# A change to a kernel

A Trainium2 kernel in Tile. Each change is traced through the code before it is run; then its result is given, and at the end why.

## The inputs

From the reference program:

~~~python
D_MODEL = 1024
BATCH = 1
SEQ = 256
DEPTH = 2
RNN_WIDTH = 1024
RNN_BLOCKS = 16
RNN_CONV = 4
LRU_C = 8.0
NSA_HEADS = 16
NSA_KV_HEADS = 4
HEAD_DIM = 64
GQA_REP = NSA_HEADS // NSA_KV_HEADS
CMP_BLOCK = 32
CMP_STRIDE = 16
CMP_HIDDEN = 128
SLC_BLOCK = 64
SLC_TOPK = 4
WINDOW = 256
Q_CHUNK = 64
FORCE_BONUS = 1.0e4
ROPE_THETA = 500000.0
ROPE_DIM = HEAD_DIM // 4
SC_WIDTH = D_MODEL
SC_CONV = 3
D_FF = 2816
FFN_CONV = 3
EPS = 1e-6
NEG = -1e30
AB_SPLITS = (RNN_WIDTH, RNN_WIDTH, NSA_HEADS * HEAD_DIM) + (NSA_KV_HEADS * HEAD_DIM,) * 6 + (3 * NSA_HEADS,)
AB_IN = sum(AB_SPLITS)
AB_MIX = RNN_WIDTH + NSA_HEADS * HEAD_DIM
GRID_W = 64
CTX_LEN = 256
MIX_W = D_MODEL
POOL_W = MIX_W // 2
POOL_GROUPS = 4
POOL_WINDOWS = (2, 4, 8, 16)
POOL_GC = POOL_W // POOL_GROUPS
MLA_HEADS = 8
QK_NOPE = 64
QK_ROPE = 32
V_HEAD = 64
Q_LORA = D_MODEL // 4
KV_LORA = D_MODEL // 4
IN_W = POOL_W + Q_LORA + KV_LORA + QK_ROPE
ROPE_AXIS = QK_ROPE // 2
ROPE_BASE = 10000.0
Q_BLOCK = 128
def setup_inputs(seed=0):
    out = dict(first_inputs(seed))
    for name, value in second_inputs(seed + 1).items():
        if name != "x":
            out[name + "_2"] = value
    return out
def setup_inputs(seed=0):
    import zlib
    import numpy as np
    out = dict(_drawn_inputs(seed))
    spreads = {}
    factors = {'norm_ffn_post': 3.023,
     'lru_b_r': 8.0,
     'lru_b_i': 6.581,
     'cmp_pe_k': 8.0,
     'cmp_pe_v': 7.321,
     'sc_conv_b': 5.784,
     'ffn_conv_b': 3.211,
     'ctx_2': 8.0,
     'c_ctx_2': 8.0,
     'ada_b_2': 3.625,
     'pool_scale_2': 50.67,
     'q_norm_2': 8.0,
     'q_up_2': 8.0,
     'kv_norm_2': 8.0,
     'kv_up_2': 5.479,
     'hy_conv_b_2': 8.0,
     'hy_fb1_2': 6.082,
     'hy_fb2_2': 5.454,
     'hy_fb3_2': 3.773,
     'hy_freq_2': 8.0}
    for name, (base, spread) in spreads.items():
        noise = np.random.default_rng([zlib.crc32(name.encode()), seed]).standard_normal(out[name].shape)
        drawn = base * np.exp(spread * noise) if base else spread * noise
        out[name] = __import__('jax').numpy.asarray(drawn.astype(out[name].dtype))
    for name, factor in factors.items():
        out[name] = (out[name] * factor).astype(out[name].dtype)
    return out
~~~

## The kernel

This version passes the check below. Parts that the changes do not touch are left out, as marked.

~~~python
import math
from contextlib import ExitStack, contextmanager, nullcontext
import numpy as np
import concourse.bass as bass
import concourse.bacc as bacc
import concourse.tile as tile
from concourse import mybir
from concourse.bass_utils import run_bass_kernel_spmd
F32 = mybir.dt.float32
F32R = mybir.dt.float32r
BF16 = mybir.dt.bfloat16
I32 = mybir.dt.int32
# ... lines 13 to 16 left out
T = 256
D = 1024
# ... lines 19 to 22 left out
TAIL = 4
# ... lines 24 to 29 stand in the diff
SPIN = {}
WIDE = {'mla': 1}
WSPLIT = {'ab': 2, 'ffn0': 2, 'sc': 2, 'mla': 1, 'ffn2': 2}
PIN = ()
EPIN = (mybir.EngineType.Activation, )
FFB = [(512 * i, 512) for i in range(5)] + [(2560, 256)]
NEG = -1.0e30
def shape_constants():
# ... lines 38 to 40 left out
    inv = (500000.0 ** (-np.arange(8) / 8.0)).astype(f)
# ... lines 42 to 59 left out
    inv = (10000.0 ** (-np.arange(0, 16, 2) / 16.0)).astype(f)
# ... lines 61 to 68 left out
    k["k_mc"], k["k_ms"], k["k_mrot"] = c.astype(f), s.astype(f), rot.astype(f)
    band = np.zeros((4, T, T))
    for g, win in enumerate((2, 4, 8, 16)):
        for q in range(T):
            lo, hi = max(q - win // 2, 0), min(q + win // 2, T)
# ... lines 74 to 90 stand in the diff
    ba = (bands * wa).astype(f).astype(np.float64)
    k["k_z"] = np.ascontiguousarray(np.concatenate([tt, np.cos(ba), -np.sin(ba)], axis=-1).astype(f).T)
    deltas = np.abs(np.linspace(math.log(1e-2) / 1.5, math.log(1e-2) / 0.3, D, dtype=f))
    dec = np.exp((-tt * deltas[None, :]).astype(f).astype(np.float64))
    r = np.zeros((128, 128 + 128 + 64 + 8))
# ... lines 96 to 109 left out
class Unit:
    def __init__(self, src, shape, pieces=(), run=None, weight=1, also=None, fine=False):
        self.src = src if isinstance(src, list) else [(slice(0, 128), src)]
        self.shape, self.pieces, self.run, self.weight, self.also, self.fine = shape, pieces, run, weight, also, fine
        self.v = self.home = None
class Kern:
    def __init__(self, ctx, tc, a):
        self.ctx, self.tc, self.nc, self.a = ctx, tc, tc.nc, a
# ... lines 118 to 124 left out
        self.ring = P("ring", 1)
        self.free = [(self.ring, f"u{i}") for i in range(RING)]
        self.more, self.upto, self.out = [], 0, []
        self.spl = P("spl", 1)
# ... lines 129 to 132 left out
        self.rows = D_("rows", 4)
        self.accp = D_("accp", 2)
        self.t8 = D_("t8", 1)
        self.sm = D_("sm", 2)
        self.vecs = D_("vecs", 4)
# ... lines 138 to 143 stand in the diff
        self.eps6 = self.const.tile([128, 1], F32, name="eps6")
# ... lines 145 to 147 left out
    def nm(self, s):
        self.n += 1
        return f"{s}{self.n}"
    def dma(self, out, src, eng=None):
# ... lines 152 to 155 left out
    def cload(self, name, shape, src=None, pool=None, eng=0):
        t = (pool or self.const).tile(shape, F32, name=self.nm(name))
        self.dma(t, self.a[name] if src is None else src, self.nc.scalar if eng == 0 else eng)
        return t
    def ps(self):
        return self.psp.tile([128, 512], F32, tag="ps", name=self.nm("ps"))
# ... lines 162 to 177 left out
    def in_order(self, *engines, behind=True):
        bb = self.nc.cur_bb.bb.instructions
        n = len(bb)
        yield
        bb, E = self.nc.cur_bb.bb.instructions, mybir.EngineType
        for e in engines or (E.PE, E.Activation, E.DVE):
            prev = next((i for i in reversed(bb[:n]) if i.engine == e), None) if behind else None
            for i in bb[n:]:
                if i.engine == e:
                    if prev is not None:
                        self.tc.add_manual_dep(i, prev.name, mybir.DependencyInfo(mybir.DependencyClass.NoSync, mybir.DependencyReason.DATA), reason="order")
                    prev = i
    def pinned(self, what):
        return self.in_order(mybir.EngineType.Activation, mybir.EngineType.DVE) if what in PIN else nullcontext()
    def add(self, units, mods=(), lo=0.08, hi=0.85):
        mods, at = list(mods), 0.0
# ... lines 194 to 200 left out
    def start(self):
        for i, u in enumerate(self.stream):
            u.at = i
            if u.run is not None or not u.pieces:
                self.order.append((u, None, True))
# ... lines 206 to 214 stand in the diff
            slots = self.more if self.more and self.nl < self.upto else self.free
# ... lines 216 to 236 left out
    def freed(self, u=None):
        slots, slot = (u or self.out.pop(0)).home
        slots.append(slot)
        self.load()
    def widen_split(self, stack, n, upto):
        pool = stack.enter_context(self.tc.tile_pool(name=self.nm("wides"), bufs=1, reuse_waits="tile"))
        self.smore, self.supto = [(pool, f"x{i}") for i in range(n)], upto
        self.ahead()
    def widen_tail(self):
        n, upto = self.tail
        if n:
            self.widen_split(self.stage, n, upto)
    def ahead(self, split=True, most=10 ** 6):
        while self.ns < len(self.order) and most and self.ns != self.limit:
            u, p, last = self.order[self.ns]
            if u.v is None:
                return
            if u.run is not None:
                self.mods(1)
                continue
            elif p is not None:
                slots = self.smore if self.smore and u.at < self.supto else self.sfree
                if not split or not slots:
                    return
                view, shape = p
                slot = slots.pop(0)
                with self.pinned("split"):
                    op = self.split(view(u.v), shape, *slot)
                op.home = slots, slot
                most -= 1
                self.order[self.ns] = (u, op, last)
                if last:
                    self.freed(u)
            self.ns += 1
# ... lines 271 to 276 left out
    def mods(self, n):
        while n and self.ns < len(self.order) and self.order[self.ns][0].run is not None and self.order[self.ns][0].v is not None:
            u = self.order[self.ns][0]
            with self.pinned("mods"):
                u.run(u.v)
# ... lines 282 to 287 stand in the diff
            self.nt += 1
        assert self.nt < self.ns
        op = self.order[self.nt][1]
        self.order[self.nt] = None
# ... lines 292 to 295 left out
        for _ in range(n):
# ... lines 297 to 301 left out
        for _ in range(n):
# ... lines 303 to 305 left out
    def raw(self):
# ... lines 307 to 314 left out
    def blk(self, w, c0, n, how="T"):
# ... lines 316 to 318 left out
        view = {"T": lambda v: v.rearrange("p j (q c) -> p j q c", c=128),
                "N": lambda v: v}[how]
        shape = [jp, n] if how == "N" else [jp, q, 128]
        return [Unit(wv[:, j:j + jn, c0:c0 + n], [jn, n], [(lambda v, b=b: view(v[:, b:b + jp, :]), shape) for b in (0, jp)])
                for j in range(0, 8, jn)]
    def rowu(self, w):
        pc = [(lambda v, i=i: v[:, i, :], [D]) for i in range(2)]
        return [Unit(w[:, i:i + 2, :], [2, D], pc) for i in range(0, w.shape[1], 2)]
    def chunk(self, w, c, vecs, fin, bias=None, mul=None, pool=None, fast=False):
# ... lines 328 to 338 stand in the diff
                            nc.vector.tensor_scalar(acc, v[:, j, :], sc, None, op0=ALU.mult)
                        elif fast and j0 + j == 7:
                            for sl in (slice(0, 512), slice(512, 1024)):
# ... lines 342 to 348 stand in the diff
                    self.fin.append((len(vecs), lambda: fin(*st.pop("acc"), *([st["g"]] if bias is not None else []))))
            return go
        def also():
            st["b"] = self.vecs.tile([128, D], F32, tag="brow", name=self.nm("b"), bufs=1)[0:1]
# ... lines 353 to 357 left out
    def flush(self, keep=0):
        while sum(n for n, _ in self.fin) > keep:
            self.fin.pop(0)[1]()
    def acc_cols(self, acc, bias, name, fast=False, then=lambda t, sl: None):
# ... lines 362 to 374 left out
        for h, ps in enumerate(self.transposed(acc)):
# ... lines 376 to 389 left out
        return bass.AP(tensor=src1d.tensor, offset=src1d.offset, ap=[[0, 128], [1, D]])
    def rowb(self, src1d, pool=None, tag="row", **kw):
        t = (pool or self.rows).tile([128, D], F32, tag=tag, name=self.nm("row"), **kw)
        self.nc.scalar.dma_start(t, self.bcast(src1d))
        return t
    def params(self, *items, func=None, eng=None):
        n = sum(s.shape[0] for it in items for s in it[1:])
        rows = self.vecs.tile([128, 128], F32, tag="prow", name=self.nm("prow"))[:n]
        group, r = {"rows": rows, "n": n, "func": func}, 0
        for name, *srcs in items:
            r0 = r
            for src in srcs:
                self.dma(rows[r:r + src.shape[0], :], src, eng)
                r += src.shape[0]
            self.par[name] = (group, r0, r - r0)
    def col(self, name):
        group, r, n = self.par[name]
        if "cols" not in group:
            ps = self.ps()
            self.nc.tensor.matmul(ps[:, :group["n"]], group["rows"], self.ident[:group["n"], :group["n"]], start=True, stop=True)
            group["cols"] = t = self.const.tile([128, group["n"]], F32, name=self.nm("pcol"))
            if group["func"] is None:
                self.nc.vector.tensor_copy(t, ps[:, :group["n"]])
            else:
                self.nc.scalar.activation(t, ps[:, :group["n"]], group["func"])
        return group["cols"][:, r:r + n]
    def preload(self, func):
        t = self.tn(1)
        self.tc.keep_in_program_order(self.nc.scalar.activation(t, self.eps6, func))
# ... lines 419 to 424 left out
        acc = self.tn(1)
# ... lines 426 to 443 left out
        fs = [self.sm.tile([128, 4, 128], F32, tag="pn", name=self.nm("hf")) for _ in range(2)]
# ... lines 445 to 468 left out
        o = self.sm.tile([128, D], F32, tag="xn", name=self.nm("xn"))
# ... lines 470 to 475 left out
    def defer(self, *steps):
        self.later.append(list(steps))
# ... lines 478 to 486 left out
    def drain(self):
        while self.later:
            self.step()
    def halves(self, ops, n, hT, pss):
        jp = 8 // len(ops)
        def go(m, ks):
            for k in ks:
                for j in range(jp):
                    jj = k * jp + j
                    self.mm(pss[m][:, :n], hT.v(lambda t: t[:, jj, m * 128:(m + 1) * 128]), ops[k].v(lambda t: t[:, j]), jj == 0, jj == 7)
# ... lines 497 to 511 left out
        rows = []
        for m, _ in enumerate(self.halves(ops, n, hT, pss)):
            r = self.sm.tile([128, 512], F32, tag="pn", name=self.nm("r"))[:, :n]
# ... lines 515 to 538 left out
        for i, ps in enumerate(pss):
# ... lines 540 to 553 left out
    def out_rows(self, acts, pss, first, last, tail=0):
        def go(i, m, act, w, hs=(0, 1)):
            for h in hs:
                self.mm(pss[m][h], act.v(lambda t: t[:, m * 128:(m + 1) * 128]), w.v(lambda t: t[:, h * 512:(h + 1) * 512]),
                        first and i == 0, last and i == len(acts) - 1)
        n = len(acts) - tail
        for i, w in enumerate(self.pieces(n)):
            act = acts[i]()
            for m in range(2):
                go(i, m, act, w)
        if tail:
            ws = [self.take() for _ in range(tail)]
            ops = [acts[n + i]() for i in range(tail)]
            with self.in_order(mybir.EngineType.PE):
                for m in range(2):
                    for h in range(2):
                        for i in range(tail):
                            go(n + i, m, ops[i], ws[i], (h,))
# ... lines 572 to 576 left out
                    t = self.sm.tile([128, 2, 2, T], F32R, tag="xn", name=self.nm("act"))
# ... lines 578 to 584 left out
    def post_rms(self, xs, pss, G, norm=True):
        nc = self.nc
        hs = [slice(0, 512), slice(512, 1024)]
# ... lines 588 to 603 left out
                o = self.sm.tile([128, D], F32, tag="xn", name=self.nm("xn"))
# ... lines 605 to 662 left out
    def ffn(self, hT, sp, conv, early=None):
        nc = self.nc
        acc = None
        nb = len(FFB)
        S = [{} for _ in FFB]
# ... lines 668 to 679 left out
                y = self.sm.tile([128, 2, T], F32, tag="pn", name=self.nm("cv"))
# ... lines 681 to 735 left out
        cw, cb = self.col("sc_conv_w").rearrange("p (k q) -> p k q", k=3), self.col("sc_conv_b")
# ... lines 737 to 756 left out
        for k, ev in enumerate((ev_cg, ev_v, ev_bg)):
# ... lines 758 to 761 left out
        acc = self.acc4()
        self.widen_tail()
        self.out_rows([lambda q=q: Op(h=yh[:, q, :], l=yl[:, q, :]) for q in range(8)], acc, True, True, TAIL)
        return acc
    def rope_T(self, out, raw, rot, C, S, n, w, b0=0):
        nc = self.nc
        ps = self.ps()
# ... lines 769 to 771 left out
        pv = ps[pr, :n * w].rearrange("p (n t) -> p n t", n=n)
        cb = C[:, None, :].to_broadcast([p, n, w])
        sb = S[:, None, :].to_broadcast([p, n, w])
        t = self.sm.tile([128, 512], F32, tag="pn", name=self.nm("rp"))
        tv = t[pr, :n * w].rearrange("p (n t) -> p n t", n=n)
        nc.vector.tensor_tensor(tv, pv, sb, op=ALU.mult)
        nc.vector.tensor_tensor(out, raw, cb, op=ALU.mult)
# ... lines 779 to 797 left out
        def first():
            self.params(("lru", *lru))
# ... lines 800 to 832 left out
        self.half = sp.tile([128, 16], F32, name="lhalf")
        nc.vector.tensor_scalar(self.half, pc[:, 40:56], 0.5, None, op0=ALU.mult)
        return pc, r, bd
    def mixer_ab(self, hT, sp, lru_stack, lp):
# ... lines 837 to 842 left out
        gates = sp.tile([128, 2, 48], F32, name="gates")
# ... lines 844 to 891 left out
        cp = cst.enter_context(tc.tile_pool(name=self.nm("cmp"), bufs=1))
        perow, w2 = self.cmpc
        C, S, rot = self.abc
        def compress(which, ps):
            kc2 = cp.tile([128, 5, 128], F32, tag="kc2", name=self.nm("kc2"), bufs=2)
            hid = cp.tile([128, 121], F32, tag="hid", name=self.nm("hid"))
# ... lines 898 to 945 left out
        def kpair(br):
            def ev(q0, n, ps):
                raw = self.sm.tile([128, 2, T], F32, tag="xn", name=self.nm("kraw"))
# ... lines 949 to 967 left out
        nc.vector.tensor_scalar(gates, gates, 0.5, 0.5, op0=ALU.mult, op1=ALU.add)
# ... lines 969 to 971 left out
            g = self.sm.tile([128, 512], F32, tag="pn", name=self.nm("g"))
# ... lines 973 to 978 left out
        self.drain()
        cst.close()
# ... lines 981 to 992 stand in the diff
        cm = sp.tile([128, 2, 15], F32, name="cm")
# ... lines 994 to 996 left out
        mkf = self.sm.tile([128, 128], F32, tag="diag", name="mkf", bufs=1)
# ... lines 998 to 1003 left out
    def compressed(self, m, p, qT, kcmp, gates):
        nc = self.nc
        cm, co, _, _ = self.masks
        mx, sm = self.tn(16), self.tn(16)
        bc = lambda t: t[:, :, None].to_broadcast([128, 16, 15])
        ps = self.ps()
# ... lines 1010 to 1015 left out
        nc.vector.tensor_reduce(sm, p, axis=AX.X, op=ALU.add)
# ... lines 1017 to 1019 left out
        nc.vector.tensor_tensor(p, p, bc(sm), op=ALU.mult)
    def nsa(self, qr, kk, vv, pc, vcmp, gates):
        nc, a = self.nc, self.a
        _, _, mk, idb = self.masks
        with self.tc.tile_pool(name=self.nm("nsa"), bufs=1) as ap:
# ... lines 1025 to 1027 left out
            def where(h):
                i, s, g = h // 2, h % 2, h // 4
                return i, s, g, kk[(g + s) % 2][s * 64:s * 64 + 64, g // 2]
# ... lines 1031 to 1050 left out
            def transposes(n):
                i, s, g, _ = where(n)
# ... lines 1053 to 1061 left out
                t = self.sm.tile([128, 2, 384], F32, tag="xn", name=self.nm("pT"))
# ... lines 1063 to 1069 left out
            def values(n):
                i, s, g, _ = where(n)
# ... lines 1072 to 1079 left out
                    nc.tensor.matmul(o[:, 128:256], v[:, 1, :], t[:, b, 256:384], start=False, stop=b == 1)
# ... lines 1081 to 1089 stand in the diff
                    transposes(n - 1)
# ... lines 1091 to 1158 left out
        x = self.sm.tile([128, 2, 256], F32, tag="pn", name=self.nm("lat"))
# ... lines 1160 to 1201 left out
        def first():
            self.flush()
            self.ctxT = self.to_hT(cx, md["A_c"], md["B_c"])
# ... lines 1205 to 1208 left out
    def pool_mla(self, hT, sp):
        nc, a = self.nc, self.a
        kT, kvT, ku = self.kT, self.kvT, self.ku
        C, S, rot = self.mc
        yT = sp.tile([128, 8, T], F32, name="yT")
        qlT = self.sm.tile([128, 2, T], F32, tag="xn", name="qlT")
        pn = self.sm.tile([128, 2, 512], F32, tag="xn", name="pn")
# ... lines 1216 to 1241 left out
            d = self.sm.tile([128, 512], F32, tag="pn", name=self.nm("d"))
# ... lines 1243 to 1273 left out
            t = self.sm.tile([128, 4, T], F32, tag="xn", name=self.nm("pT"))
# ... lines 1275 to 1299 left out
        for _ in range(4):
# ... lines 1301 to 1305 left out
        acc = self.acc4()
        self.out_rows(self.pair_ops(yT, 8), acc, True, True, TAIL)
        return acc
    def hy_units(self):
# ... lines 1310 to 1316 stand in the diff
            rows += self.rowu(wo[q0 * 128:(q0 + 4) * 128, :].rearrange("(q p) n -> p q n", p=128))
        return x1 + v + raw + x0 + rows
# ... lines 1319 to 1341 stand in the diff
            y = self.sm.tile([128, 512], F32, tag="pn", name=self.nm("hc"))
            for e in range(n):
                p, o = ps[:, e * T:(e + 1) * T], y[:, e * T:(e + 1) * T]
                q = 8 * sec + q0 + e
                nc.scalar.activation(o, p, AF.Identity, bias=cb[:, q:q + 1], scale=cw[:, 1, q:q + 1])
# ... lines 1347 to 1351 left out
        def ev_x1(q0, n, ps):
            nc.scalar.copy(vx[:, q0:q0 + n, :], pairs(conv(1, q0, n, ps), n))
        def ev_v(q0, n, ps):
            v = vx[:, q0:q0 + n, :]
            nc.vector.tensor_tensor(v, v, pairs(conv(2, q0, n, ps), n), op=ALU.mult)
        def ev_x0(q0, n, ps):
# ... lines 1358 to 1381 stand in the diff
            hs[h] = [self.sm.tile([128, 2, 512], F32, tag="xn", name=self.nm("hs")) for _ in range(2)]
            for m in range(2):
                s, d = hs[h][0][:, m, :], hs[h][1][:, m, :]
# ... lines 1385 to 1392 stand in the diff
                nc.vector.tensor_tensor(t, pss[1], dec[:, m, cs], op=ALU.mult)
                if m == 0:
                    nc.vector.memset(t[0:1, :], 0.0)
                nc.vector.tensor_tensor(d, s, t, op=ALU.subtract)
                nc.vector.tensor_tensor(s, s, t, op=ALU.add)
        def spectrum_k(h):
            K[h] = k = sp.tile([128, 5, 512], F32, tag="K", name=self.nm("K"))
# ... lines 1400 to 1430 stand in the diff
                nc.vector.tensor_tensor(y[:, f, :], pr, kr, op=ALU.mult)
                nc.vector.tensor_tensor(y[:, f, :], y[:, f, :], t, op=ALU.subtract)
                t = self.sm.tile([128, 512], F32, tag="pn", name=self.nm("pn"))
                nc.vector.tensor_tensor(t, pr, ki, op=ALU.mult)
# ... lines 1435 to 1467 stand in the diff
        acts = self.pair_ops(vx, 8)
        self.out_rows(acts[:4], acc, True, False)
        inverse(1)
        for _ in range(3):
            self.freed()
# ... lines 1473 to 1490 left out
    def moe(self, xs, md, gb, post):
# ... lines 1492 to 1494 left out
        one = self.ctx.enter_context(tc.tile_pool(name="mone", bufs=1, side="right", reuse_waits="tile"))
        kc = self.cload("k_moe", [128, 328], pool=one)
        slots, eids = kc[:, 0:128], kc[:, 320:328]
# ... lines 1498 to 1506 left out
        ps = self.ps()
# ... lines 1508 to 1516 left out
            t = self.sm.tile([128, 8, 128], F32, tag="xn", name=self.nm("zT"))
# ... lines 1518 to 1524 left out
        def route(m, pl):
# ... lines 1526 to 1542 left out
            def gates():
# ... lines 1544 to 1553 left out
        with self.in_order():
# ... lines 1555 to 1563 left out
            gates = [route(0, l0)]
            l1 = logits(1, b1)
            self.preload(AF.Exp)
            if post:
                self.done(TAIL, False)
            self.ahead(most=3)
            gates.append(route(1, l1))
# ... lines 1571 to 1592 stand in the diff
            nc.vector.tensor_scalar(over, ps[:, 0:8], 128.5, None, op0=ALU.is_gt)
            gt = f32(one, [8, 8], "gt")
            nc.vector.tensor_tensor(gt, over[:, None, :].to_broadcast([128, 8, 8]), below, op=ALU.mult)
            nc.vector.tensor_reduce(ork, gt, axis=AX.X, op=ALU.add)
# ... lines 1597 to 1603 stand in the diff
                    for m in range(2):
                        nc.vector.tensor_tensor(tmp, src[:, m, :], oh, op=ALU.mult)
# ... lines 1606 to 1615 stand in the diff
                S = got["S"] = f32(wk, [2, 128], "S", bufs=1)
                for m in range(2):
                    nc.vector.tensor_scalar(S[:, m, :], slots, pcol(m), None, op0=ALU.is_equal)
                got["x"] = x = f32(wk, [8, 128], "raw", bufs=1)
                got["st"] = wk.tile([128, 2, 128], F32R, tag="ST", name=self.nm("ST"))
                pss = [self.ps(), self.ps()]
                for m in range(2):
                    for j in range(8):
                        i = j % 4
                        nc.tensor.matmul(pss[j // 4][:, i * 128:(i + 1) * 128], xs[m][:, j * 128:(j + 1) * 128], S[:, m, :], start=m == 0 and i == 0, stop=m == 1 and i == 3)
                for f in meanwhile:
                    f()
                for j in range(8):
                    p = pss[j // 4][:, j % 4 * 128:j % 4 * 128 + 128]
                    if both and j > 3:
                        nc.vector.tensor_scalar(x[:, j, :], p, A[:, j:j + 1], B[:, j:j + 1], op0=ALU.mult, op1=ALU.add)
                    else:
                        nc.scalar.activation(x[:, j, :], p, AF.Identity, scale=A[:, j:j + 1], bias=B[:, j:j + 1])
                if not both:
                    slots_T()
# ... lines 1636 to 1697 left out
        def experts(pcols, gcols, meanwhile=(), then=()):
# ... lines 1699 to 1733 left out
                f()
# ... lines 1735 to 1741 stand in the diff
            dyn = lambda w: [w[bass.ds(ev, 1), :, :].rearrange("o k n -> (o k) n")]
            self.stream = self.moe_units(dyn(wg), dyn(wu), dyn(wd), [0])
            self.order, self.nl, self.ns, self.nt, self.upto = [], 0, 0, 0, len(self.stream)
# ... lines 1745 to 1769 left out
def body(ctx, tc, a, stages):
    K = Kern(ctx, tc, a)
# ... lines 1772 to 1774 left out
    rows = lambda v: v.rearrange({1: "(r p) -> r p", 2: "k (r p) -> (k r) p", 3: "l k (r p) -> (l k r) p"}[len(v.shape)], p=128)
# ... lines 1776 to 1779 left out
    def params(n):
        names = set(K.par)
        if n == 0:
            if has("mla", "ffn2", "hy", "moe"):
                K.params(("c_2", rows(a["c_2"])), ("c_ctx", rows(a["c_ctx_2"])), func=AF.Silu)
            if has("ffn0"):
                K.params(("conv0", rows(a["ffn_conv_w"][0]), rows(a["ffn_conv_b"][0])))
            if has("sc"):
                K.params(*[(n, rows(a[n][0])) for n in ("sc_conv_w", "sc_conv_b")])
        else:
            if has("ffn1"):
                K.params(("conv1", rows(a["ffn_conv_w"][1]), rows(a["ffn_conv_b"][1])))
            if has("mla", "ffn2", "hy", "moe"):
# ... lines 1793 to 1799 stand in the diff
        K.params(("c", rows(a["c"])), func=AF.Silu)
    place = PLACE or {"ab0": [(0, 0), (0, 1)], "ab": [(0, 2), (0, 3), (0, 4)], "ffn0": [(0, 5), (1, 0), (1, 1), (1, 2), (1, 3)],
             "sc": [(1, 4)], "ffn1": [(2, 0), (2, 1), (1, 5), (2, 2)],
             "mla": [(2, 3), (2, 4)], "ffn2": [(2, 5), (3, 0), (3, 1), (3, 2), (3, 3)], "hy": [(3, 4), (3, 5)], "moe": []}
# ... lines 1804 to 1806 left out
    first = next(s for s in STAGES if s in stages)
# ... lines 1808 to 1820 left out
    for s in STAGES:
        if s not in stages:
            continue
        more = []
        if s == "ab":
            u, more = K.ab_units()
# ... lines 1827 to 1849 left out
    ident = K.cload("k_ident", [128, 130])
    K.ident, K.two = ident[:, :128], ident[:30, 128:130]
    K.preload(AF.Silu)
    xs = []
# ... lines 1854 to 1866 left out
    if "ab" not in stages:
        K.drain()
    stack = lambda: ExitStack()
# ... lines 1870 to 1872 left out
        K.stage, K.tail = ExitStack(), (WSPLIT.get(s, 0), ends[s])
# ... lines 1874 to 1908 left out
        K.rest = lambda: K.affine_hT(hT, 1, K.transposed(x1), A, B)
# ... lines 1910 to 1913 left out
        rows = K.ln_rows(l, k)
# ... lines 1915 to 1917 left out
        sp = open_stage("ab")
# ... lines 1919 to 1929 left out
        sp = open_stage("ffn0")
# ... lines 1931 to 1936 left out
        sp = open_stage("sc")
# ... lines 1938 to 1946 left out
            t = K.sm.tile([128, D], F32, tag="xn", name=K.nm("ctx"))
# ... lines 1948 to 1952 left out
        sp = open_stage("ffn1")
# ... lines 1954 to 1966 left out
    if "mla" in stages:
        K.drain()
        sp = open_stage("mla")
# ... lines 1970 to 1972 left out
            acc = K.pool_mla(hT, sp)
# ... lines 1974 to 1996 stand in the diff
        K.flush()
        K.drain()
        K.moe(xs, md[3], gb, post)
# ... lines 2000 to 2017 left out
STAGES = ("ab", "ffn0", "sc", "ffn1", "mla", "ffn2", "hy", "moe")
# ... lines 2019 to 2028 left out
~~~

## The check

Each version is built for the chip and then run in the instruction-level simulator with its race detector on. The run must end, and the outputs must be finite and agree with the reference within bounds. A version can fail by a data race, a semaphore race, a deadlock, NaN or inf, wrong values, a read of memory that it has not written, or a refusal by the build. The simulator fills memory that was never written with NaN and refuses most reads of bytes that still belong to an earlier tile. Tile gives a tile its slot at its first write; tiles of one tag take their slots in the order in which the code first writes them, while other ready work may be reordered; a deadlock over slots is found when the kernel is built.

## Change 1, to the kernel above

~~~diff
--- before.py
+++ after.py
@@ -24,6 +24,8 @@
 MRING = 7
 MSPLIT = 0
 STEP2 = 1
+HS = 2
+LATE = 1
 ABK = 16
 PLACE = None
 BEHIND = 0
@@ -74,17 +76,19 @@
             band[g, lo:hi, q] = 1.0 / (hi - lo)
             band[g, q, q] -= 1.0
     k["k_band"] = band.astype(f)
-    fr = np.arange(T)
-    ph = 2 * np.pi * ((t[:, None] * fr[None, :]) % 512) / 512
+    fr = np.concatenate([np.arange(0, T, 2), np.arange(1, T, 2)])
+    w = 2 * np.pi / 512
+    ph = w * (t[:, None] * fr[None, :] % 512)
     alt = np.where(t % 2 == 0, 1.0, -1.0)
-    C, S0 = np.cos(ph), -np.sin(ph)
-    S0[:, 0] = 0.0
-    S1 = S0.copy(); S1[:, 0] = alt
     k["k_alt"] = alt.reshape(T, 1).astype(f)
-    Gr = np.cos(ph.T) * np.where(fr == 0, 1.0, 2.0)[:, None] / 512
-    Gi = -np.sin(ph.T) * 2.0 / 512
-    Gi[0] = alt / 512
-    k["k_four"] = np.concatenate([C, S1, Gr, Gi]).astype(f)
+    half = w * ((2 * t[:128, None] + 1) * fr[None, :] % 1024) / 2
+    fwd = np.stack([np.cos(half), -np.sin(half)])
+    inv = np.where(fr == 0, 1.0, 2.0)[None, :, None] / 512 * fwd.transpose(0, 2, 1)
+    fwd[1, :, 0] = alt[:128]
+    inv[1, 0] = alt[:128] / 512
+    fwd = fwd.reshape(2, 128, 2, 128).transpose(2, 1, 0, 3).reshape(256, 256)
+    inv = inv.reshape(2, 2, 128, 128)
+    k["k_four"] = np.concatenate([np.cos(ph), -np.sin(ph), fwd, np.concatenate([inv[0, 0], inv[1, 1]], 1), np.concatenate([inv[0, 1], inv[1, 0]], 1)]).astype(f)
     tt = np.linspace(0.0, 1.0, T, dtype=f)[:, None]
     wa = (f(2.0 * math.pi / T) * t.astype(f))[:, None]
     bands = np.linspace(1e-4, 15, 16, dtype=f)[None, :]
@@ -138,6 +142,7 @@
         self.n = 0
         self.stream, self.order, self.fin, self.later, self.par = [], [], [], [], {}
         self.at, self.rest, self.between, self.limit, self.loading = {}, None, None, None, True
+        self.odd = 0
         self.nl = self.ns = self.nt = 0
         self.onesb = self.const.tile([128, 128], F32, name="onesb")
         nc.gpsimd.memset(self.onesb, 1.0)
@@ -206,9 +211,9 @@
             else:
                 self.order += [(u, p, k == len(u.pieces) - 1) for k, p in enumerate(u.pieces)]
         self.load()
-    def widen(self, stack, n, upto):
-        pool = stack.enter_context(self.tc.tile_pool(name=self.nm("wide"), bufs=1, reuse_waits="tile"))
-        self.more, self.upto = [(pool, f"v{i}") for i in range(n)], upto
+    def widen(self, stack, n, upto, late=0):
+        pools = [stack.enter_context(self.tc.tile_pool(name=self.nm("wide"), bufs=1, reuse_waits="tile")) for _ in range(n)]
+        self.more, self.upto = [(p, "v") for p in pools[late:] + pools[:late]], upto
         self.load()
     def load(self):
         while self.loading and self.nl < len(self.stream):
@@ -282,6 +287,16 @@
             self.freed(u)
             self.ns += 1
             n -= 1
+    def half_mod(self):
+        if self.ns < len(self.order):
+            u = self.order[self.ns][0]
+            if u.run is not None and u.v is not None:
+                with self.in_order(mybir.EngineType.DVE):
+                    u.run(u.v, (self.odd,))
+                if self.odd:
+                    self.freed(u)
+                    self.ns += 1
+                self.odd = 1 - self.odd
     def take(self):
         self.ahead()
         while self.order[self.nt][0].run is not None:
@@ -328,11 +343,11 @@
         nc, wv = self.nc, w.rearrange("(j p) n -> p j n", p=128)
         st = {}
         def run(j0):
-            def go(v):
-                if j0 == 0:
+            def go(v, js=(0, 1)):
+                if j0 == 0 and 0 in js:
                     self.flush(keep=2 - len(vecs))
                     st["acc"] = [self.accp.tile([128, D], F32, tag="acc", name=self.nm("acc")) for _ in vecs]
-                for j in range(2):
+                for j in js:
                     for s, acc in zip(vecs, st["acc"]):
                         sc = self.col(s)[:, j0 + j:j0 + j + 1]
                         if j0 + j == 0:
@@ -342,7 +357,7 @@
                                 self.last = nc.vector.scalar_tensor_tensor(acc[:, sl], v[:, j, sl], sc, acc[:, sl], op0=ALU.mult, op1=ALU.add)
                         else:
                             self.last = nc.vector.scalar_tensor_tensor(acc, v[:, j, :], sc, acc, op0=ALU.mult, op1=ALU.add)
-                if j0 == 6:
+                if j0 == 6 and 1 in js:
                     if bias is not None:
                         acc = st["acc"][0]
                         nc.gpsimd.tensor_tensor(acc[0:1, :], acc[0:1, :], st["b"], op=ALU.add)
@@ -981,12 +996,15 @@
         oT = self.nsa(qr, kk, vv, pc, vcmp, gates)
         lru_stack.close()
         self.limit = None
-        self.flush()
+        if self.odd:
+            self.half_mod()
         self.preload(AF.Sqrt)
         self.widen_tail()
         acc = self.acc4()
         acts = self.pair_ops(hsc, 8) + self.pair_ops(oT, 8)
-        self.out_rows(acts, acc, True, True, TAIL)
+        self.out_rows(acts[:8], acc, True, False)
+        self.flush()
+        self.out_rows(acts[8:], acc, False, True, TAIL)
         return acc
     def nsa_masks(self, sp):
         nc, a = self.nc, self.a
@@ -1081,9 +1099,7 @@
                 if s == 1:
                     nc.vector.tensor_copy(oT[:, i, :], po.pop(i)[:, 0:T])
             for n in range(18):
-                if n % 2:
-                    with self.in_order(mybir.EngineType.DVE):
-                        self.mods(1)
+                self.half_mod()
                 if n < 16:
                     scores(n)
                 if 1 <= n < 17:
@@ -1310,7 +1326,9 @@
         a = self.a
         w, wo = a["hy_in_w_2"][0], a["hy_out_w_2"][0]
         x0, x1, v = (self.blk(w, c, 512) + self.blk(w, c + 512, 512) for c in (0, 1024, 2048))
-        raw = [Unit([(slice(0, 64), a["hy_fout_2"][0])], [2048]), Unit(a["k_dec"].rearrange("(m p) c -> p m c", p=128), [2, 1024]),
+        skip = a["hy_skip_2"][0]
+        skip = bass.AP(tensor=skip.tensor, offset=skip.offset, ap=[[D, 1], [0, 2], [1, D]])
+        raw = [Unit([(slice(0, 64), a["hy_fout_2"][0].rearrange("k (s n) -> k s n", s=2)), (slice(64, 65), skip)], [2, 1024]), Unit(a["k_dec"].rearrange("(m p) c -> p m c", p=128), [2, 1024]),
                Unit(a["k_four"].rearrange("(g p) n -> p g n", p=128), [8, 256])]
         rows = []
         for q0 in (0, 4):
@@ -1319,23 +1337,48 @@
     def hy_setup(self, sp):
         nc, a = self.nc, self.a
         w1 = sp.tile([64, 3, 64], F32, name="fw")
-        nc.scalar.dma_start(w1[:33, 0, :], a["hy_fw1_2"][0])
-        nc.scalar.dma_start(w1[:, 1, :], a["hy_fw2_2"][0])
-        nc.scalar.dma_start(w1[:, 2, :], a["hy_fw3_2"][0])
         fb = sp.tile([64, 4], F32, name="fb")
-        for i, n in enumerate(("hy_fb1_2", "hy_fb2_2", "hy_fb3_2", "hy_freq_2")):
-            nc.scalar.dma_start(fb[:, i:i + 1], a[n][0].rearrange("(p o) -> p o", o=1))
-        for i in range(3):
-            nc.vector.tensor_tensor(fb[:, i:i + 1], fb[:, i:i + 1], fb[:, 3:4], op=ALU.mult)
-        z = self.cload("k_z", [33, T], pool=sp)
-        w = self.col("hy")
-        cw, cb, sk = w[:, 0:72].rearrange("p (k q) -> p k q", k=3), w[:, 72:96], w[:, 96:104]
         alt = sp.tile([128, 2, 1], F32, name="alt")
-        nc.scalar.dma_start(alt, a["k_alt"].rearrange("(m p) o -> p m o", p=128))
-        self.hy = w1, fb, z, cw, cb, sk, alt
+        z = sp.tile([33, T], F32, name="z")
+        last = sp.tile([65, T], F32, name="fl")
+        c1 = 6.28125
+        c2 = float((np.float32(2 * math.pi - c1).view(np.uint32) & np.uint32(0xFFFFF000)).view(np.float32))
+        c3 = 2 * math.pi - c1 - c2
+        hid = [z]
+        def load():
+            eng = nc.scalar
+            eng.dma_start(w1[:33, 0, :], a["hy_fw1_2"][0])
+            eng.dma_start(w1[:, 1, :], a["hy_fw2_2"][0])
+            eng.dma_start(w1[:, 2, :], a["hy_fw3_2"][0])
+            for i, n in enumerate(("hy_fb1_2", "hy_fb2_2", "hy_fb3_2", "hy_freq_2")):
+                eng.dma_start(fb[:, i:i + 1], a[n][0].rearrange("(p o) -> p o", o=1))
+            eng.dma_start(z, a["k_z"])
+            eng.dma_start(alt, a["k_alt"].rearrange("(m p) o -> p m o", p=128))
+        def first():
+            for i in range(3):
+                nc.vector.tensor_tensor(fb[:, i:i + 1], fb[:, i:i + 1], fb[:, 3:4], op=ALU.mult)
+            nc.vector.memset(last[64:65, :], 0.0)
+            nc.vector.memset(last[64:65, 0:1], 1.0)
+            w = self.col("hy")
+            self.hy = hid, w[:, 0:72].rearrange("p (k q) -> p k q", k=3), w[:, 72:96], alt
+        def layer(i):
+            x = hid[-1]
+            ps = self.ps()
+            nc.tensor.matmul(ps[:64, :T], w1[:x.shape[0], i, :], x, start=True, stop=True)
+            y = last[0:64] if i == 2 else sp.tile([64, T], F32, tag="fy", name=self.nm("fy"), bufs=2)
+            k = sp.tile([64, T], F32, tag="fk", name=self.nm("fk"))
+            nc.vector.tensor_scalar(y, ps[:64, :T], fb[:, 3:4], fb[:, i:i + 1], op0=ALU.mult, op1=ALU.add)
+            nc.vector.tensor_scalar(k, y, 1.0 / (2 * math.pi), 12582912.0, op0=ALU.mult, op1=ALU.add)
+            nc.vector.tensor_scalar(k, k, 12582912.0, None, op0=ALU.subtract)
+            for c in (c1, c2, c3):
+                nc.vector.scalar_tensor_tensor(y, k, -c, y, op0=ALU.mult, op1=ALU.add)
+            nc.vector.tensor_scalar(y, y, 3.1415925, -3.1415925, op0=ALU.min, op1=ALU.max)
+            nc.scalar.activation(y, y, AF.Sin)
+            hid.append(last if i == 2 else y)
+        return load, first, lambda: layer(0), lambda: layer(1), lambda: layer(2)
     def hyena(self, hT, sp):
         nc, a = self.nc, self.a
-        w1, fb, z, cw, cb, sk, alt = self.hy
+        hid, cw, cb, alt = self.hy
         vx = sp.tile([128, 8, T], F32, name="vx")
         x0 = sp.tile([128, 8, T], F32, name="x0")
         def conv(sec, q0, n, ps):
@@ -1358,24 +1401,6 @@
             nc.scalar.copy(x0[:, q0:q0 + n, :], pairs(conv(0, q0, n, ps), n))
         def block(ev, h, **kw):
             self.proj_T(4, hT, lambda q0, n, ps: ev(4 * h + q0, n, ps), **kw)
-        c1 = 6.28125
-        c2 = float((np.float32(2 * math.pi - c1).view(np.uint32) & np.uint32(0xFFFFF000)).view(np.float32))
-        c3 = 2 * math.pi - c1 - c2
-        hid = [z]
-        def layer(i):
-            x = hid[-1]
-            ps = self.ps()
-            nc.tensor.matmul(ps[:64, :T], w1[:x.shape[0], i, :], x, start=True, stop=True)
-            y = sp.tile([64, T], F32, tag="fy", name=self.nm("fy"), bufs=2)
-            k = sp.tile([64, T], F32, tag="fk", name=self.nm("fk"))
-            nc.vector.tensor_scalar(y, ps[:64, :T], fb[:, 3:4], fb[:, i:i + 1], op0=ALU.mult, op1=ALU.add)
-            nc.vector.tensor_scalar(k, y, 1.0 / (2 * math.pi), 12582912.0, op0=ALU.mult, op1=ALU.add)
-            nc.vector.tensor_scalar(k, k, 12582912.0, None, op0=ALU.subtract)
-            for c in (c1, c2, c3):
-                nc.vector.scalar_tensor_tensor(y, k, -c, y, op0=ALU.mult, op1=ALU.add)
-            nc.vector.tensor_scalar(y, y, 3.1415925, -3.1415925, op0=ALU.min, op1=ALU.max)
-            nc.scalar.activation(y, y, AF.Sin)
-            hid.append(y)
         hs, K, Y, vn = {}, {}, {}, {}
         def taps(h):
             cs = slice(h * 512, h * 512 + 512)
@@ -1385,8 +1410,8 @@
                 pss = []
                 for k in range(2):
                     ps = self.ps()
-                    fv = fo[:64, k * D + h * 512:k * D + h * 512 + 512]
-                    nc.tensor.matmul(ps, hid[-1][:, m * 128:(m + 1) * 128], fv, start=True, stop=True)
+                    n = 65 - k
+                    nc.tensor.matmul(ps, hid[-1][:n, m * 128:(m + 1) * 128], fo[:n, k, cs], start=True, stop=True)
                     pss.append(ps)
                 t = self.sm.tile([128, 512], F32, tag="pn", name=self.nm("pn"))
                 nc.vector.tensor_tensor(s, pss[0], dec[:, m, cs], op=ALU.mult)
@@ -1400,31 +1425,32 @@
             for i in range(4):
                 ps = self.ps()
                 for m in range(2):
-                    nc.tensor.matmul(ps, dft[:, i // 2, m, (i % 2) * 128:(i % 2) * 128 + 128], hs[h][i // 2][:, m, :], start=m == 0, stop=m == 1)
+                    nc.tensor.matmul(ps, four[:, 2 * (i // 2) + m, (i % 2) * 128:(i % 2) * 128 + 128], hs[h][i // 2][:, m, :], start=m == 0, stop=m == 1)
                 nc.scalar.copy(k[:, i, :], ps)
                 if i == 0:
                     nc.scalar.copy(k[:, 4, :], ps)
-                if i == 2:
-                    nc.vector.memset(k[0:1, 2, :], 0.0)
             ps = self.ps()
             for m in range(2):
                 nc.tensor.matmul(ps[0:1, :], alt[:, m, :], hs[h][0][:, m, :], start=m == 0, stop=m == 1)
             nc.scalar.copy(k[0:1, 4, :], ps[0:1, :])
         def v_rows(h):
+            e = self.sm.tile([128, 2, 4, 128], F32, tag="xn", name=self.nm("fold"))
+            v = vx[:, 4 * h:4 * h + 4, :]
+            for i, op in enumerate((ALU.add, ALU.subtract)):
+                nc.vector.tensor_tensor(e[:, i], v[:, :, 0:128], v[:, :, 255:127:-1], op=op)
             vn[h] = t = sp.tile([128, 2, 512], F32, tag="vn", name=self.nm("vn"))
-            for m in range(2):
+            for i in range(2):
                 ps = self.ps()
                 for q in range(4):
-                    nc.tensor.transpose(ps[:, q * 128:(q + 1) * 128], vx[:, 4 * h + q, m * 128:(m + 1) * 128], self.ident)
-                nc.scalar.copy(t[:, m, :], ps)
+                    nc.tensor.transpose(ps[:, q * 128:(q + 1) * 128], e[:, i, q, :], self.ident)
+                nc.scalar.copy(t[:, i, :], ps)
         def product(h):
             k = K[h]
             Y[h] = y = sp.tile([128, 4, 512], F32, tag="Y", name=self.nm("Y"))
             for f in range(2):
                 pr, pi = self.ps(), self.ps()
                 for p, i in ((pr, 0), (pi, 1)):
-                    for m in range(2):
-                        nc.tensor.matmul(p, dft[:, i, m, f * 128:(f + 1) * 128], vn[h][:, m, :], start=m == 0, stop=m == 1)
+                    nc.tensor.matmul(p, four[:, 4 + f, i * 128:(i + 1) * 128], vn[h][:, (f + i) % 2, :], start=True, stop=True)
                 kr, ki, kb = k[:, f, :], k[:, 2 + f, :], k[:, 4 if f == 0 else 1, :]
                 t = self.sm.tile([128, 512], F32, tag="pn", name=self.nm("pn"))
                 nc.vector.tensor_tensor(t, pi, ki, op=ALU.mult)
@@ -1435,33 +1461,32 @@
                 nc.vector.tensor_tensor(y[:, 2 + f, :], pi, kb, op=ALU.mult)
                 nc.vector.tensor_tensor(y[:, 2 + f, :], y[:, 2 + f, :], t, op=ALU.add)
         def inverse(h):
-            for q in range(4):
+            for q in (0, 2):
                 ps = self.ps()
-                for i in range(4):
-                    nc.tensor.matmul(ps[:, :T], Y[h][:, i, q * 128:(q + 1) * 128], idf[:, i // 2, i % 2, :], start=i == 0, stop=i == 3)
-                v = vx[:, 4 * h + q, :]
-                nc.vector.scalar_tensor_tensor(v, v, sk[:, 4 * h + q:4 * h + q + 1], ps[:, :T], op0=ALU.mult, op1=ALU.add)
-                nc.vector.tensor_tensor(v, v, x0[:, 4 * h + q, :], op=ALU.mult)
-        block(ev_x1, 0)
-        layer(0)
-        block(ev_x1, 1)
-        layer(1)
-        block(ev_v, 0)
-        layer(2)
-        block(ev_v, 1)
+                pv = ps.rearrange("p (q e t) -> p q e t", q=2, e=2)
+                for e in range(2):
+                    for o in range(2):
+                        for n, (i, w) in enumerate((((0, 0), (3, 1)), ((1, 0), (2, 1)))[o]):
+                            nc.tensor.matmul(pv[:, e, o, :], Y[h][:, i, (q + e) * 128:(q + e + 1) * 128], four[:, 6 + o, w * 128:(w + 1) * 128], start=n == 0, stop=n == 1)
+                odd = self.sm.tile([128, 2, 128], F32, tag="pn", name=self.nm("odd"))
+                nc.scalar.copy(odd, pv[:, :, 1, :])
+                v = vx[:, 4 * h + q:4 * h + q + 2, :]
+                nc.vector.tensor_tensor(v[:, :, 0:128], pv[:, :, 0, :], odd, op=ALU.add)
+                nc.vector.tensor_tensor(v[:, :, 255:127:-1], pv[:, :, 0, :], odd, op=ALU.subtract)
+                nc.vector.tensor_tensor(v, v, x0[:, 4 * h + q:4 * h + q + 2, :], op=ALU.mult)
+        for ev in (ev_x1, ev_v):
+            for h in range(2):
+                block(ev, h)
         fo, dec, four = (self.raw() for _ in range(3))
-        dec = dec
-        four = four.rearrange("p (i k m) n -> p i k m n", i=2, k=2)
-        dft, idf = four[:, 0], four[:, 1]
+        v_rows(0)
         taps(0)
-        v_rows(0)
         block(ev_x0, 0)
         spectrum_k(0)
         product(0)
+        v_rows(1)
         taps(1)
         block(ev_x0, 1)
         inverse(0)
-        v_rows(1)
         spectrum_k(1)
         product(1)
         acc = self.acc4()
@@ -1571,22 +1596,24 @@
         self.dense.close()
         self.loading = True
         wk = self.ctx.enter_context(tc.tile_pool(name="mwk", bufs=2, reuse_waits="tile"))
-        self.widen(self.ctx, MRING, len(self.stream))
+        self.widen(self.ctx, MRING, len(self.stream), LATE)
         self.smore = []
         if MSPLIT:
             self.widen_split(self.ctx, MSPLIT, len(self.stream))
         acc = one.tile([128, 2, D], F32, name="acc")
         row = [self.rowb(a[n][1, 0], wk, t, bufs=1) for n, t in (("ln_g_2", "yh"), ("ln_b_2", "yl"))]
-        def start(m):
+        def start(m, k):
             with self.in_order(mybir.EngineType.DVE):
-                nc.vector.scalar_tensor_tensor(acc[:, m], xs[m], math.sqrt(2.0), row[0], op0=ALU.mult, op1=ALU.mult)
-                nc.vector.scalar_tensor_tensor(acc[:, m], row[1], math.sqrt(2.0), acc[:, m], op0=ALU.mult, op1=ALU.add)
+                if k == 0:
+                    nc.vector.scalar_tensor_tensor(acc[:, m], xs[m], math.sqrt(2.0), row[0], op0=ALU.mult, op1=ALU.mult)
+                else:
+                    nc.vector.scalar_tensor_tensor(acc[:, m], row[1], math.sqrt(2.0), acc[:, m], op0=ALU.mult, op1=ALU.add)
         posk = one.tile([128, 4, 2, 1], F32, name="posk")
         gatek = one.tile([128, 4, 2, 1], F32, name="gatek")
         ek = one.tile([128, 4], F32, name="ek")
         eki = one.tile([128, 5], I32, name="eki")
         over, ork, tmp = (one.tile([128, 8], F32, name=n) for n in ("over", "ork", "otmp"))
-        def overfull():
+        def count():
             ps = self.ps()
             for m in range(2):
                 nc.tensor.matmul(ps[:, 0:8], oneb, selb[:, m, :], start=m == 0, stop=m == 1)
@@ -1597,7 +1624,8 @@
             nc.vector.memset(posk, 0.0)
             nc.vector.memset(gatek, 0.0)
             nc.vector.memset(ek, 0.0)
-            for k in range(3):
+        def full(k):
+            with self.in_order(mybir.EngineType.DVE):
                 oh = self.tn(8)
                 nc.vector.scalar_tensor_tensor(oh, ork, float(k), over, op0=ALU.is_equal, op1=ALU.mult)
                 for src, dst in ((pos, posk), (gate, gatek)):
@@ -1606,10 +1634,12 @@
                         nc.vector.tensor_reduce(dst[:, k, m, :], tmp, axis=AX.X, op=ALU.add)
                 nc.vector.tensor_tensor(tmp, eids, oh, op=ALU.mult)
                 nc.vector.tensor_reduce(ek[:, k:k + 1], tmp, axis=AX.X, op=ALU.add)
+        def full_end():
             nc.vector.tensor_scalar(posk, posk, -128.0, None, op0=ALU.add)
             nc.vector.tensor_reduce(tmp[:, 0:1], over, axis=AX.X, op=ALU.add)
             nc.vector.tensor_copy(eki[:, 0:4], ek)
             nc.vector.tensor_copy(eki[:, 4:5], tmp[:, 0:1])
+        overfull = [count, *[lambda k=k: full(k) for k in range(3)], full_end]
         def gather(pcol, both=False, meanwhile=()):
             got = {}
             def first():
@@ -1735,7 +1765,7 @@
             self.drain()
         wg, wu, wd = a["moe_gate_2"][0], a["moe_up_2"][0], a["moe_down_2"][0]
         experts([lambda m, e=e: pos[:, m, e:e + 1] for e in range(8)], [lambda m, e=e: gate[:, m, e:e + 1] for e in range(8)],
-                [*gates, lambda: self.preload(AF.Silu), lambda: self.ahead(most=2)], [self.ahead, lambda: self.defer(lambda: start(0), lambda: start(1), overfull)])
+                [*gates, lambda: self.preload(AF.Silu), lambda: self.ahead(most=2)], [self.ahead, lambda: self.defer(*[lambda: None] * 9, *[lambda m=m, k=k: start(m, k) for m in range(2) for k in range(2)], *[lambda: None] * 20, *overfull)])
         n_over = nc.values_load(eki[0:1, 4:5], min_val=0, max_val=3)
         with tc.For_i(0, n_over, 1):
             ev = nc.values_load(eki[0:1, 0:1], engines=(mybir.EngineType.SP,), min_val=0, max_val=7)
@@ -1793,7 +1823,7 @@
                 K.params(("ada_b", rows(a["ada_b_2"])), ("ln_g", rows(a["ln_g_2"])))
                 K.params(("ln_b", rows(a["ln_b_2"])), *[(n, rows(a[n + "_2"][0])) for n in ("q_norm", "kv_norm", "pool_scale") if has("mla")])
             if has("hy"):
-                K.params(("hy", *[rows(a[n][0]) for n in ("hy_conv_w_2", "hy_conv_b_2", "hy_skip_2")]))
+                K.params(("hy", *[rows(a[n][0]) for n in ("hy_conv_w_2", "hy_conv_b_2")]))
         names = [n for n in K.par if n not in names]
         K.defer(*[lambda: None] * 3, lambda: [K.col(n) for n in names])
     if md[0]:
@@ -1974,23 +2004,31 @@
         post = K.post_ln(xs, acc, md[2]["G_1"])
         K.stage.close()
     mst.close()
+    if "hy" in stages:
+        hst = stack()
+        net = K.hy_setup(pool(hst, "net"))
     if "ffn2" in stages:
         sp = open_stage("ffn2")
         hT = enter(md[2], "A_2", "B_2", K.ln_cols(0, 0))
         affine(0, 0)
+        if "hy" in stages:
+            K.defer(net[0], *[lambda: None] * HS, *net[1:])
         with spin("ffn2"):
             acc = K.ffn(hT, sp, None)
         post = K.post_ln(xs, acc, md[2]["G_2"])
         K.stage.close()
     if "hy" in stages:
+        if "ffn2" not in stages:
+            K.defer(*net)
+        K.drain()
         sp = open_stage("hy")
         hT = enter(md[3], "A_1", "B_1", K.ln_cols(0, 1))
-        K.hy_setup(sp)
         affine(0, 1)
         with spin("hy"):
             acc = K.hyena(hT, sp)
         post = K.post_ln(xs, acc, md[3]["G_1"])
         K.stage.close()
+        hst.close()
     if "moe" in stages:
         gb = K.ln_cols(1, 0)
         K.ahead(False)
~~~

### Trace

1. Hunks in order.
   - Constants `HS = 2`, `LATE = 1`.
   - `k_four` rebuilt: even then odd frequencies, half-sample forward table, packed inverse.
   - `self.odd`.
   - `widen` makes n pools with tag "v" and a rotation.
   - `half_mod` added; `chunk.go` takes `js`.
   - `mixer_ab`: `flush` moved between two `out_rows` calls; nsa loop calls `half_mod`.
   - `hy_units`: `fo` becomes [2, 1024] with a skip row on partition 64.
   - `hy_setup` returns five steps; `last` is [65, T].
   - `taps`, `spectrum_k`, `v_rows`, `product` and `inverse` use the new layout; hyena reordered.
   - moe: `start` and `overfull` cut into deferred steps.
   - `hy` params lose skip; pool "net" opens before ffn2 and closes after hy.

2. `k_four` shape. cos(ph) gives 256 rows and -sin(ph) 256. `fwd` is (2,128,256), reshaped [i,t,f,k], transposed to [f,t,i,k], giving 256x256. `inv` is (2,2,128,128), two concatenations of 128x256. The total is 1024 rows, which matches the Unit shape `[8, 256]`. Groups: 0-1 cos, 2-3 -sin, 4-5 forward per f, 6 = inv[0,0]|inv[1,1], 7 = inv[0,1]|inv[1,0].

3. Is the folded forward transform right? With x = w·k·(t+1/2), the mirror sample 255-t has angle πk - x. The cosine becomes (-1)^k cos x, and -sin becomes (-1)^k sin x. Even k: real needs the sum, imaginary the difference. Odd k: real needs the difference, imaginary the sum. The code reads `vn[h][:, (f + i) % 2, :]`: (0,0)→0, (0,1)→1, (1,0)→1, (1,1)→0, where 0 is the sum. All four agree. The modulus 1024 before the division by 2 is a full 512 turn.

4. Nyquist sits in imaginary column 0: `fwd[1, :, 0] = alt[:128]`, applied to the difference. alt[255-t] = -alt[t], so the sum over 256 samples equals alt·(v[t]-v[255-t]). The inverse uses `inv[1, 0] = alt[:128] / 512`, antisymmetric too. `inv` is a fresh product, so the later write to `fwd` does not alter it. `k[0:1, 4, :]` still holds the kernel's Nyquist from `alt`.

5. The memset of `k[0:1, 2, :]` is gone. Does row 0 of the imaginary spectrum hold junk? -sin(ph) at k=0 is -sin(0), so every weight in that column is a signed zero and the matmul gives 0 for finite taps. The cross terms `pi*ki` and `pr*ki` vanish in row 0. The removed line is covered by the table.

6. The filter spectrum has no half shift while v does. The product carries exactly the input's half shift, and the inverse evaluates at t+1/2, which cancels it. Scale: 1/512 for k=0, 2/512 otherwise. Re(Y e^{ix}) = Yr cos - Yi sin, and `inv[1]` carries -sin.

7. `inverse`. o=0 takes Y index 0 (real even) with group 6 w=0, and 3 (imaginary odd) with group 6 w=1: the symmetric part. o=1 takes 1 with inv[0,1] and 2 with inv[1,0]: the antisymmetric part. Then v[t] = sym + odd and v[255-t] = sym - odd. `255:127:-1` names 255 down to 128, 128 elements. Each tensor_tensor has one PSUM input, the other being `odd` in SBUF, which respects the Trainium skill's PSUM page (a second PSUM tensor input would read as zeros).

8. Four groups share one bank: q=0, e=0, o=0 spans columns 0-127, and so on. Each opens with start=True. Could a start destroy an earlier group? The Trainium skill's PSUM page says it clears bits of the bank, not data, and each two-matmul group is complete before the next opens. Data stays readable.

9. Skip. `last[64:65, :]` is zeroed, then element 0 is set to 1. `fo[:65, 0, cs]` includes the skip row; k=1 uses n=64 and leaves it out. Tap 0 therefore gains skip times dec[0], and dec at tt=0 is exp(0)=1 in the printed formula; any later adjustment of dec is left out. Row 64 of `fo` is written by the second source `(slice(64, 65), skip)`, pattern [1][0×2][D], onto [1,2,1024]. Partition starts 0 and 64 are legal.

10. Slots in hyena. Tag "xn" has 2 slots. `v_rows(0)` takes one for `fold`, finished by its transposes. `taps(0)` takes two for hs, freed by `spectrum_k(0)`. `v_rows(1)` comes after that, then `taps(1)`. `vn` for h=1 is first written after `product(0)`; Y for h=1 after `inverse(0)`. No tile needs a slot whose last reader comes later.

11. Does `inverse(0)` overwrite input still needed? It writes vx columns q 0-3, and `v_rows(1)` reads q 4-7. `inverse(1)` follows `product(1)`. `out_rows(acts[:4])` uses the first half after `inverse(0)`.

12. The network steps. `layer(2)` writes `last[0:64]`, appends `last`; `self.hy` is set in `first`. Both are run before hyena, at the latest by `K.drain()`. `fb`, `w1`, `z` are loaded by the first step. "hy" columns are 72+24=96, matching `72:96`. "net" opens before stage ffn2 and closes after stage hy, last in first out. Size: 768+16+8+1024+1024+2048+1024 = 5912 bytes per partition before padding. The ffn2 total cannot be formed from the printed lines.

13. `half_mod`. 18 calls alternate js (0,) and (1,), giving up to 9 units as before. At j0==0 the first half allocates acc; at j0==6 the second half closes. Could `ahead` rerun a half-done unit through `mods`? Inside nsa the printed lines show no take, and the trailing `if self.odd: self.half_mod()` comes before `out_rows`. That prevents double accumulation.

14. `flush` after the first 8 acts. acc stays open in PSUM while finishers use `ps`; finishers already run from `mods` inside `take`, through `self.flush(keep=...)`. Flags: the first call has start at i=0 and no stop, the second no start and stop at the end. One group per bank.

15. `widen`: each slot gets its own pool with tag "v", and `(p, "v")` pairs are distinct slots. LATE=1 only rotates the order. All lists have n entries.

16. moe deferral. `start(m,0)` writes acc and `start(m,1)` adds, in order. They now follow 9 empty steps. Where experts first add into `acc` and how often a step is taken are left out; the printed lines show no earlier reader. The pieces of `overfull` keep their order: count, memsets, full(0..2), full_end, and the `drain` in `experts` stands before `values_load`.

17. Forecast: the algebra, slots and PSUM groups close. The riskiest new access is the reversed fold and its inverse, closed by `(f + i) % 2` with groups 6 and 7. What remains open is unseen: the moe step count and the ffn2 space. A pass is expected.

Verdict before the run: it passes the check (chance of passing: 80 in 100).

### Result

The version passed the check.

## Why change 1 passed

A near version deadlocked:

~~~text
DeadlockException: Deadlock detected!
Tile h1934_12070 (needed by I-12072, InstTensorCopy from kernel.py::179) is waiting for a slot of tag 'w3h' of pool 'spl' (bufs=1); all of that tag's slots are held by h1901_11847.
Tile u1936_12074 (needed by I-12075, InstDMACopy from kernel.py::158) is waiting for a slot of tag 'u3' of pool 'ring' (bufs=1); all of that tag's slots are held by u1910_11902.
Tile fold1928_12028 (needed by I-12029, InstTensorTensor from kernel.py::1440) is waiting for a slot of tag 'xn' of pool 'sm' (bufs=2); all of that tag's slots are held by hs1920_12007, hs1921_12008.
[cut]
~~~

From that version to this one:

~~~diff
--- before.py
+++ after.py
@@ -1479,13 +1479,13 @@
                 block(ev, h)
         fo, dec, four = (self.raw() for _ in range(3))
+        v_rows(0)
         taps(0)
-        v_rows(0)
         block(ev_x0, 0)
         spectrum_k(0)
         product(0)
+        v_rows(1)
         taps(1)
         block(ev_x0, 1)
         inverse(0)
-        v_rows(1)
         spectrum_k(1)
         product(1)
~~~

The place most easily broken is tag `xn` of pool `sm`, which has two slots (`self.sm = D_("sm", 2)`). Change 1 makes `v_rows` allocate a `fold` tile there. `taps(h)` takes both slots for `hs[h]`, and they are last read by the matmuls of `spectrum_k(h)`.

The near version wrote `taps(0)` before `v_rows(0)`. Its message shows `fold1928` waiting while `hs1920` and `hs1921` hold both slots. `taps` names two `hs` tiles, then two `ps` and one `pn` for each of two `m`, 1922 to 1927, so 1928 is the next name and the case is h = 0.

The wait is likely circular through PSUM. `v_rows` and `spectrum_k` both take tag `ps`, and tiles of one tag are first written in code order. The `ps` tiles of `spectrum_k(0)` therefore come behind those of `v_rows(0)`, which need `fold`, which needs `hs` released. The message does not print this link, nor why the split and ring tiles wait; they likely queue behind it.

`v_rows(0)` before `taps(0)`, and `v_rows(1)` before `taps(1)`, let the transposes of `fold` come first, so its slot frees without `spectrum_k`. The code and the slot-order rule decide this. The kernel before change 1 had no `fold`, so `v_rows` after `taps` was harmless there.

On a chip. No chip run of this version is shown, and a pass in the simulator leaves that open.

The trace in hindsight. The forecast was right. Step 10 decided it: `fold` is finished by its transposes before `taps` takes both slots. It did not name the shared `ps` order that likely makes the reverse order circular.

Step 7 is false in "Each tensor_tensor has one PSUM input": two of the three in `inverse` do, while the last multiplies `v` by `x0`, both in SBUF. The 5912 bytes in step 12 hold on recount.

Steps 9, 12, 13 and 16 rest partly on left-out lines: later edits of `dec`, ffn2 space, takes inside `nsa`, and the step count before `acc` is used. The pass settles these for the build and the simulator.

To carry over. When a change adds a scratch tile to a shared tag, count that tag's slots at each call and check whether the holders' last reader is queued, through another shared tag such as PSUM, behind the work that needs the new tile.
